# A change to a kernel

A Trainium2 kernel in raw Bass. Each change is traced through the code before it is run; then its result is given, and at the end why.

## The inputs

From the reference program:

~~~python
D_MODEL = 1024
BATCH = 1
SEQ = 256
DEPTH = 1
MLA_HEADS = 8
MLA_NOPE = 64
MLA_ROPE = 32
MLA_QK = MLA_NOPE + MLA_ROPE
MLA_V = 64
MLA_W = MLA_HEADS * MLA_V
MLA_Q_RANK = 256
MLA_KV_RANK = 128
ROPE_THETA = 10000.0
Q_BLOCK = 128
RWKV_HEADS = 8
RWKV_N = 64
RWKV_W = RWKV_HEADS * RWKV_N
DECAY_LORA = 64
AAA_LORA = 64
GATE_LORA = 128
MIX_W = MLA_W + RWKV_W
MLA_IN = MLA_Q_RANK + MLA_KV_RANK + MLA_ROPE
RWKV_IN = 3 * RWKV_W + DECAY_LORA + AAA_LORA + GATE_LORA
IN_W = MLA_IN + RWKV_IN
N_GROUPS = 4
EXPERTS_PER_GROUP = 8
N_EXPERTS = N_GROUPS * EXPERTS_PER_GROUP
TOP_K = 2
D_EXPERT = 256
NORM_EPS = 1e-6
LNX_EPS = 64e-5
DEPTH_2 = 2
A_HEADS = 8
A_NOPE = 64
A_ROPE = 32
A_KV_RANK = 128
A_V_DIM = 64
A_SCALE = (A_NOPE + A_ROPE) ** -0.5
IDX_HEADS = 8
IDX_DIM = 64
TOPK_MAX = 256
B_HEADS = 4
B_QK_DIM = 64
B_V_DIM = 2 * B_QK_DIM
C_HEADS = 16
C_GROUPS = 4
C_HPG = C_HEADS // C_GROUPS
C_DIM = 64
CMP_LEN = 32
CMP_STRIDE = 16
CMP_HIDDEN = 128
SEL_BLOCK = 64
SEL_TOPN = 16
def setup_inputs(seed=0):
    out = dict(first_inputs(seed))
    for name, value in second_inputs(seed + 1).items():
        if name != "x":
            out[name + "_2"] = value
    return out
def setup_inputs(seed=0):
    import zlib
    import numpy as np
    out = dict(_drawn_inputs(seed))
    spreads = {}
    factors = {'g_cq': 3.49,
     'rw_w2': 3.15,
     'rw_k_k': 4.184,
     'rw_k_a': 4.534,
     'rw_lnx_g': 2.893,
     'rw_lnx_b': 3.533,
     'b_group': 5.366,
     'b_expert': 4.38,
     'norm_mix_2': 5.955,
     'norm_ffn_2': 6.47,
     'norm_final_2': 8.102,
     'ev_kv_gain_2': 8.0,
     'ev_lambda_2': 7.837,
     'ev_subln_2': 8.0,
     'od_cmp_pe_2': 15.657}
    for name, (base, spread) in spreads.items():
        noise = np.random.default_rng([zlib.crc32(name.encode()), seed]).standard_normal(out[name].shape)
        drawn = base * np.exp(spread * noise) if base else spread * noise
        out[name] = __import__('jax').numpy.asarray(drawn.astype(out[name].dtype))
    for name, factor in factors.items():
        out[name] = (out[name] * factor).astype(out[name].dtype)
    return out
~~~

## The kernel

This version passes the check below. Parts that the changes do not touch are left out, as marked.

~~~python
import itertools
import math
from collections import namedtuple
from contextlib import ExitStack
import numpy as np
import concourse.bass as bass
from concourse import mybir
ALU = mybir.AluOpType
ACT = mybir.ActivationFunctionType
AX_X = mybir.AxisListType.X
F32 = mybir.dt.float32
BF16 = mybir.dt.bfloat16
F16 = mybir.dt.float16
I32 = mybir.dt.int32
P = 128
SEQ = 256
TT = SEQ // P
D = 1024
KC = D // P
# ... lines 20 to 34 left out
IN_W = MLA_IN + RW_IN
N_GROUPS, PER_GROUP = 4, 8
N_EXPERTS = N_GROUPS * PER_GROUP
D_EXPERT = 256
CAP = 32
# ... lines 40 to 52 stand in the diff
EVEN_SPLITS = [512, 256, 128, 32, 512, 64, 8, 512, 512, 512]
EVEN_IN = sum(EVEN_SPLITS)
TOP_KEYS = 64
ODD_SPLITS = [1024] + [256] * 6 + [48]
ODD_IN = sum(ODD_SPLITS)
# ... lines 58 to 64 left out
def shape_constants():
# ... lines 66 to 78 left out
    half = P // 2
    i, j = t[:, None], t[None, :]
    upto = (i <= j).astype(np.float32) - (i < half)
    before = (i < j).astype(np.float32) - (i < half)
# ... lines 83 to 87 left out
    for n in range(HALF_LEVELS + 1):
        b = 1 << n
        lev.append((r // (2 * b) == col // (2 * b)) & (r % (2 * b) < b) & (col % (2 * b) >= b))
# ... lines 91 to 110 left out
def stream(pe, into, still, moving, n):
    for _ in range(n):
# ... lines 113 to 116 left out
class Stage:
    def __init__(self, nc, name, names):
        self.nc, self.name, self.names = nc, name, names
    def __enter__(self):
        self.sems = [self.nc.alloc_semaphore(f"{self.name}_{n}") for n in self.names]
# ... lines 122 to 126 left out
class Held:
# ... lines 128 to 131 left out
    def take(self, name, names):
        own = [self.nc.alloc_semaphore(f"{name}_{n}") for n in names]
        self.sems.setdefault(name, []).extend(own)
        return own
# ... lines 136 to 147 left out
class Room:
    def __init__(self, flat):
        self.flat, self.at = flat, 0
    def take(self, shape, dtype=F32):
        n = math.prod(shape[1:])
        words = n if dtype == F32 else n // 2
        own = self.flat[:, self.at:self.at + words]
        self.at += words
        assert self.at <= self.flat.shape[1]
        if dtype != F32:
            own = own.bitcast(dtype)
        names = "abcdef"[:len(shape) - 1]
        return own.rearrange(f"p ({' '.join(names)}) -> p {' '.join(names)}", **dict(zip(names, shape[1:])))
class Projection:
    NAMES = ["gain_in", "w0_in", "w1_in", "recips", "rstd", "normed", "turned", "high_T", "low_T", "hi_ready", "lo_ready", "product",
             "moved", "norm_link"]
    def __init__(self, nc, name, ctx, con, src, gain, w, tiles, y, first, late=None, rooms=None, ready=None, psum=None, gcol=None):
        sb = lambda n, s, d=F32: ctx.enter_context(nc.sbuf_tensor(f"{name}_{n}", s, d))
        self.late, self.ready = late, ready
        big_sb = (lambda n, s, d=F32: rooms[n].take(s, d)) if rooms else sb
        self.nc, self.con, self.src, self.gain, self.w, self.tiles, self.y = nc, con, src, gain, w, tiles, y
        self.wt, self.first = first
        big = max(n for _, n in tiles)
        self.xn = ready if ready is not None else big_sb("xn", [P, TT, D])
# ... lines 172 to 178 left out
        if psum:
            self.pT, self.pY = psum
        else:
            self.pT = ctx.enter_context(nc.psum_tensor(f"{name}_pT", [P, 4, 512], F32))
            self.pY = ctx.enter_context(nc.psum_tensor(f"{name}_pY", [P, 2, TT, 512], F32))
    def take(self, sems):
        (self.gain_in, w0_in, w1_in, self.recips, self.rstd, self.normed, self.turned, self.high_T, self.low_T, self.hi_ready,
         self.lo_ready, self.product, self.moved, self.norm_link) = sems
        self.w_in = [w0_in, w1_in]
    def first_loads(self, sp):
        wv = self.w.rearrange("(p c) n -> p c n", p=P)
        for k, (at, n) in enumerate(self.tiles[:2]):
# ... lines 191 to 204 left out
        at, n = self.tiles[k]
        sp.wait_ge(self.lo_ready, k - 1)
        sp.dma_start(self.wt[:, k % 2, :, 0:n], self.w.rearrange("(p c) n -> p c n", p=P)[:, :, at:at + n]).then_inc(self.w_in[k % 2], 16)
    def high_part(self, act, k):
# ... lines 209 to 217 left out
        self.nc.scalar.activation(self.w_hi[:, k % 2, :, 0:n], self.wt[:, k % 2, :, 0:n], ACT.Copy,
# ... lines 219 to 224 left out
    def begin_act(self, act):
# ... lines 226 to 231 left out
        if self.ready is None:
# ... lines 233 to 235 left out
            self.nc.scalar.activation(self.xn[:, 1, :], self.src[:, 1, :], ACT.Copy,
# ... lines 237 to 240 left out
        for c in range(KC):
            act.wait_ge(self.turned, c // 2 + 1)
            self.nc.scalar.activation(self.sT_hi[:, c, :], self.pT[:, c // 2, c % 2 * SEQ:(c % 2 + 1) * SEQ], ACT.Copy,
# ... lines 244 to 306 left out
        at, n = self.tiles[k]
# ... lines 308 to 310 left out
class Following(Projection):
    NAMES = Projection.NAMES + ["squared", "rows_done"]
    def __init__(self, nc, name, ctx, con, src, xn, gain, w, tiles, y, first, rooms, psum, first_sums):
        super().__init__(nc, name, ctx, con, src, gain, w, tiles, y, first, rooms=rooms, ready=xn, psum=psum)
        self.first_sums = first_sums
        self.halves = ctx.enter_context(nc.sbuf_tensor(f"{name}_halves", [P, TT, 2], F32))
    def take(self, sems):
        super().take(sems[:-2])
        self.squared, self.rows_done = sems[-2:]
# ... lines 320 to 327 left out
    def norm_act(self, act, t):
        act.wait_ge(self.recips, t + 1)
        self.nc.scalar.activation(self.stats[:, 2, t:t + 1], self.stats[:, 1, t:t + 1], ACT.Sqrt, scale=float(D)).then_inc(self.rstd, 1)
# ... lines 331 to 372 left out
        at, n = self.tiles[k]
# ... lines 374 to 385 left out
class OutWeights:
    NAMES = ["wo0_in", "wo1_in", "wo2_in", "wo3_in", "wo_hi", "wo_lo"]
    def __init__(self, nc, room, w_out, slots, loads_at, highs_at, lows_at):
        self.nc, self.slots, self.loads_at, self.highs_at, self.lows_at = nc, slots, loads_at, highs_at, lows_at
        self.hi, self.lo = (room.take([P, KC, D], F16) for _ in range(2))
        self.source = w_out.rearrange("(c p) n -> p c n", p=P)
    def take(self, sems, whole):
        self.arrived, self.whole = sems[0:4], whole
        self.high, self.low = sems[4:6]
    def load(self, sp, c):
        slot = self.slots[c]
        if c >= 4:
            sp.wait_ge(self.low, max(b for b in range(c) if self.slots[b] == slot) + 1)
        sp.dma_start(self.whole[slot], self.source[:, c, :]).then_inc(self.arrived[slot], 16)
    def high_part(self, act, c):
        act.wait_ge(self.arrived[self.slots[c]], c // 4 * 16 + 16)
        self.nc.scalar.activation(self.hi[:, c, :], self.whole[self.slots[c]], ACT.Copy, scale=W_SCALE).then_inc(self.high, 1)
# ... lines 403 to 422 left out
def feed_forward(nc, ctx, sems, name, con, oT, out, rooms, pB, wt, first_in, first_rows, gain, n_blocks, w_gate, w_up, w_down, x, xn, freed,
                 start=(), following=None, last=None):
    NJ = D_EXPERT // P
# ... lines 426 to 433 left out
    gated, hidden = (late.take([P, 2, NJ * SEQ]) for _ in range(2))
# ... lines 435 to 442 left out
    pG, pU = pB[:, 0:2, :], pB[:, 2:4, :]
    pY = pB[:, 4:8, :].rearrange("p (t h) n -> p t (h n)", t=TT)
# ... lines 445 to 496 left out
    def scalar(act):
# ... lines 498 to 506 left out
        def gate_of(e, s):
            act.wait_ge(up_done, e + 3)
            act.wait_ge(hidden_ready, e + 1)
            nc.scalar.activation(gated[:, s, :], pG[:, s, :], ACT.Silu, scale=1.0 / W_SCALE).then_inc(silu_done, 1)
# ... lines 511 to 514 left out
        def hidden_high(e, s):
            act.wait_ge(hidden_ready, e + 3)
            copy(h_hi[:, s, :], hidden[:, s, :]).then_inc(hidden_hi, 1)
# ... lines 518 to 533 left out
        def norm(i):
            t = order[i]
            act.wait_ge(x_recips, i + 1)
            nc.scalar.activation(st[:, 2, t:t + 1], st[:, 1, t:t + 1], ACT.Sqrt, scale=float(D)).then_inc(x_roots, 1)
# ... lines 538 to 562 left out
        for t in range(TT):
# ... lines 564 to 567 left out
            if last:
# ... lines 569 to 573 left out
                nc.scalar.activation(end_st[:, 2, t:t + 1], end_st[:, 1, t:t + 1], ACT.Sqrt, scale=float(D)).then_inc(end_roots, 1)
                act.wait_ge(end_roots, t + 1)
                copy(x[:, t, 0:512], xn[:, t, 0:512], end_st[:, 2, t:t + 1]).then_inc(end_left, 1)
    def vector(dve):
# ... lines 578 to 587 left out
        def gate_by(e, s):
            dve.wait_ge(silu_done, e + 1)
            nc.vector.scalar_tensor_tensor(hidden[:, s, :], pU[:, s, :], 1.0 / W_SCALE, gated[:, s, :], ALU.mult,
                                           ALU.mult).then_inc(hidden_ready, 1)
# ... lines 592 to 594 left out
        def hidden_low(e, s):
            dve.wait_ge(hidden_hi, e + 1)
            less(h_lo[:, s, :], hidden[:, s, :], 1.0, h_hi[:, s, :]).then_inc(hidden_lo, 1)
# ... lines 598 to 606 left out
        def norm(i):
# ... lines 608 to 612 left out
            nc.vector.tensor_scalar(xn[:, t, 512:D], xn[:, t, 512:D], st[:, 2, t:t + 1], None, ALU.mult).then_inc(normed, 1)
# ... lines 614 to 619 left out
        def add_final(t, n):
            own = x[:, t, half_of(n)]
            dve.wait_ge(summed, 2 * t + n + 1)
            nc.vector.scalar_tensor_tensor(own, pY[:, t, half_of(n)], 1.0 / W_SCALE, own, ALU.mult, ALU.add).then_inc(x_final, 1)
# ... lines 624 to 626 left out
        def end_norm(t):
# ... lines 628 to 631 left out
            nc.vector.tensor_scalar(x[:, t, 512:D], xn[:, t, 512:D], end_st[:, 2, t:t + 1], None, ALU.mult).then_inc(end_right, 1)
        dve.sem_inc(hidden_ready, 2)
# ... lines 634 to 786 left out
MOE_NAMES = ["up0_in", "up1_in", "down0_in", "down1_in", "weight0_in", "weight1_in", "zeroed", "up_hi", "up_lo", "down_hi", "down_lo",
             "up_done", "silu_done", "hidden_ready", "hidden_hi", "hidden_lo", "down_done", "summed", "vlink", "x_turned", "pick_turned",
             "x_hi", "x_lo", "wT_out", "stored", "ring_in"]
X_ORDER = [(t, half) for half in range(2) for t in range(TT)]
def all_experts(nc, con, keep, w_gate, w_up, w_down, scratch, x, ring, slots, pB, sems, x_summed):
    (up0_in, up1_in, down0_in, down1_in, weight0_in, weight1_in, zeroed, up_hi, up_lo, down_hi, down_lo, up_done, silu_done,
     hidden_ready, hidden_hi, hidden_lo, down_done, summed, vlink, x_turned, pick_turned, x_hi, x_lo, wT_out, stored, ring_in) = sems
    up_in, down_in, weight_in = [up0_in, up1_in], [down0_in, down1_in], [weight0_in, weight1_in]
    NJ = D_EXPERT // P
    n_blocks = N_EXPERTS
    pairs = (n_blocks - 1) // 2
    gain, ident16 = keep.gain, keep.marks[:, 0:P]
    combine = lambda e: scratch[e].rearrange("(o n) -> o n", o=1).broadcast_to([P, SEQ])
    room = Room(ring.rearrange("p n c -> p (n c)"))
    w_up32, w_down32 = room.take([P, 2, 2, KC, D_EXPERT]), room.take([P, 2, 2, D])
    hT_hi, hT_lo = (room.take([P, KC, SEQ], F16) for _ in range(2))
    wT = room.take([P, SEQ])[0:N_EXPERTS]
    wu_hi, wu_lo = (room.take([P, 2, 2, KC, D_EXPERT], F16) for _ in range(2))
    wd_hi, wd_lo = (room.take([P, 2, NJ, D], F16) for _ in range(2))
    weight = room.take([P, 2, SEQ])
    gated, hidden = (room.take([P, 2, NJ * SEQ]) for _ in range(2))
    h_hi, h_lo = (room.take([P, 2, NJ * SEQ], F16) for _ in range(2))
    zeros = room.take([P, 512], F16)
    pG, pU = pB[:, 0:2, :], pB[:, 2:4, :]
    pY = pB[:, 4:8, :].rearrange("p (t h) n -> p t (h n)", t=TT)
    turned = lambda c: (pG, pU)[c // 4][:, c // 2 % 2, c % 2 * SEQ:(c % 2 + 1) * SEQ]
# ... lines 813 to 823 left out
    def sync(sp):
        def load(e, s):
# ... lines 826 to 828 left out
            sp.wait_ge(hidden_ready, e + 1)
# ... lines 830 to 832 left out
        for arrived in slots:
# ... lines 834 to 843 left out
    def scalar(act):
        def split_up(e, s, turn):
            act.wait_ge(up_in[s], turn * 32 + 32)
            act.wait_ge(up_done, e + 1)
            for m in range(2):
                ins = nc.scalar.activation(wu_hi[:, s, m, :, :], w_up32[:, s, m, :, :], ACT.Copy,
                                           scale=W_SCALE)
            ins.then_inc(up_hi, 1)
        def rest(e, s, turn):
            act.wait_ge(up_done, e + 3)
            act.wait_ge(hidden_ready, e + 1)
            nc.scalar.activation(gated[:, s, :], pG[:, s, :], ACT.Silu,
                                 scale=1.0 / W_SCALE).then_inc(silu_done, 1)
            act.wait_ge(down_done, e + 1)
            act.wait_ge(down_in[s], turn * 16 + 16)
            nc.scalar.activation(wd_hi[:, s, :, :], w_down32[:, s, :, :], ACT.Copy,
                                 scale=W_SCALE).then_inc(down_hi, 1)
            act.wait_ge(hidden_ready, e + 3)
            nc.scalar.activation(h_hi[:, s, :], hidden[:, s, :], ACT.Copy).then_inc(hidden_hi, 1)
        act.wait_ge(ring_in, 1)
        act.wait_ge(x_turned, 1)
        for c in range(KC):
            ins = nc.scalar.activation(hT_hi[:, c, :], turned(c), ACT.Copy, scale=gain[:, c:c + 1])
        ins.then_inc(x_hi, 1)
        blocks_with_next(act, split_up, rest)
    def vector(dve, ring_read):
        dve.wait_ge(ring_in, 1)
        nc.vector.memset(zeros[:], 0.0).then_inc(zeroed, 1)
        dve.sem_inc(hidden_ready, 2)
# ... lines 873 to 883 left out
        def rest(e, s, turn):
            dve.wait_ge(silu_done, e + 1)
            into = hidden[:, s, :]
            ins = nc.vector.scalar_tensor_tensor(into, pU[:, s, :], 1.0, gated[:, s, :], ALU.mult, ALU.mult)
# ... lines 888 to 891 left out
            nc.vector.tensor_tensor(into3, into3, by, ALU.mult).then_inc(hidden_ready, 1)
# ... lines 893 to 899 left out
        nc.vector.tensor_scalar(wT[:], pY[0:N_EXPERTS, 0, 0:SEQ], 1.0 / W_SCALE, None, ALU.mult).then_inc(wT_out, 1)
# ... lines 901 to 907 left out
        for t, half in X_ORDER:
            own = slice(half * 512, (half + 1) * 512)
            nc.vector.scalar_tensor_tensor(x[:, t, own], pY[:, t, own], 1.0 / W_SCALE, x[:, t, own], ALU.mult, ALU.add)\
                .then_inc(x_summed, 1)
    def tensor(pe):
        def all_sums(start, stop):
            for t in range(TT):
                for h in range(2):
                    ins = nc.tensor.matmul(pY[:, t, h * 512:(h + 1) * 512], zeros[:, 0:P], zeros[:],
                                           start=start, stop=stop, skip_group_check=True)
            return ins
        def up(e, s, turn):
            pe.wait_ge(up_lo, e + 3)
            for m, p in enumerate((pG, pU)):
# ... lines 922 to 929 left out
        def down(e, s, turn):
            pe.wait_ge(down_lo, e + 3)
            pe.wait_ge(hidden_lo, e + 1)
            for t in range(TT):
                for j in range(NJ):
                    at = j * SEQ + t * P
                    for h, w in ((h_hi, wd_hi), (h_hi, wd_lo), (h_lo, wd_hi)):
                        for half in range(2):
                            ins = nc.tensor.matmul(pY[:, t, half * 512:(half + 1) * 512],
# ... lines 939 to 944 left out
        for c in range(KC):
            for t in range(TT):
                for n, part in enumerate(keep.parts):
                    ins = nc.tensor.matmul(turned(c)[:, t * P:(t + 1) * P], part[:, t, c::KC], ident16, start=(n == 0),
                                           stop=(n == 1))
        ins.then_inc(x_turned, 1)
        for t in range(TT):
            ins = nc.tensor.transpose(pY[0:N_EXPERTS, 0, t * P:(t + 1) * P], keep.pick[:, t].rearrange("p g e -> p (g e)"),
# ... lines 953 to 970 left out
def ring_plan():
    last, times, plan = list(range(RING)), [1] * RING, [(n, 1, None) for n in range(RING)]
    for n in range(RING, N_LOADS):
        late = n >= N_LOADS - RING
        slot = min((at for at in range(RING) if not (late and at in (*WT_SLOTS, MIX_SLOT))), key=lambda at: last[at])
        times[slot] += 1
        plan.append((slot, times[slot], last[slot]))
        last[slot] = n
    return plan
def ring_load(views, slots, sources, n):
    turn, at = divmod(n, 3 * GROUP)
    kind, i = divmod(at, GROUP)
    width = D if kind == 2 else D_EXPERT
    slot = ring_plan()[n][0]
    return views[slot].rearrange("p (c n) -> p c n", n=width), sources[kind](turn * GROUP + i), slots[slot]
FEW_NAMES = ["used", "gathered", "h_ready", "pick_split", "slots_turned", "slots_ready", "silu_done", "hidden_ready", "hidden_turned",
             "hidT_ready", "y_left", "y_right", "scattered", "summed", "vlink", "weights_summed", "weighted", "half_down", "last_in",
             "selected"]
def few_experts(nc, con, keep, views, slots, sources, x, h, y, room, small, pB, sems, x_summed, xn_hi, xn_lo, select):
    (used, gathered, h_ready, pick_split, slots_turned, slots_ready, silu_done, hidden_ready, hidden_turned, hidT_ready, y_left, y_right,
     scattered, summed, vlink, weights_summed, weighted, half_down, last_in, selected) = sems
    NJ = D_EXPERT // P
# ... lines 993 to 1004 stand in the diff
    weight_sums = pY[:, 1, 1, 0:N_EXPERTS].rearrange("p (g e) -> p g e", e=GROUP)
    def sync(sp):
        for n in range(RING, N_LOADS - GROUP):
            sp.wait_ge(used, plan[n][2] // GROUP + 1)
            into, source, arrived = ring_load(views, slots, sources, n)
            sp.dma_start(into, source).then_inc(arrived, 16)
        for half in range(2):
            own = slice(half * 512, (half + 1) * 512)
            for n in range(N_LOADS - GROUP, N_LOADS):
                sp.wait_ge(used, plan[n][2] // GROUP + 1)
                into, source, arrived = ring_load(views, slots, sources, n)
                sp.dma_start(into[:, :, own], source[:, :, own]).then_inc(last_in if half else arrived, 16)
        sp.wait_ge(used, max(n for n in range(N_LOADS) if plan[n][0] in WT_SLOTS) // GROUP + 1)
    def scalar(act):
# ... lines 1019 to 1035 stand in the diff
                act.wait_ge(half_down, 1)
            act.wait_ge(weighted, 1)
            if g > 0:
                act.wait_ge(scattered, g)
            nc.scalar.activation(y[:, 0:512], pD[:, 0, :], ACT.Copy, scale=slot_weight[:, g:g + 1]).then_inc(y_left, 1)
    def vector(dve, weigh_experts):
# ... lines 1042 to 1049 left out
        def add_half(half):
            for t in range(TT):
                dve.wait_ge(summed, TT * half + t + 1)
                into = x[:, t, half * 512:(half + 1) * 512]
                nc.vector.tensor_tensor(into, into, pY[:, t, half, :], ALU.add).then_inc(x_summed, 1)
        keep_gathered(0)
        weigh_experts()
        for t in range(TT):
            select(t, GROUP, N_EXPERTS).then_inc(selected, 1)
        pick = keep.pick.rearrange("p t g e -> p t (g e)")
        link(nc.vector.tensor_copy(pick16[0][:], pick))
        nc.vector.tensor_tensor(pick16[1][:], pick, pick16[0][:], ALU.subtract).then_inc(pick_split, 1)
# ... lines 1062 to 1070 stand in the diff
            if g == 0:
                dve.wait_ge(weights_summed, 1)
                link(nc.vector.tensor_tensor(own_weights[:], weight_sums, con["set_rows"].unsqueeze(1).broadcast_to(
                    [P, N_SETS, GROUP]), ALU.mult))
                link(nc.vector.tensor_reduce(slot_weight[:], own_weights[:], AX_X, ALU.add))
                dve.sem_inc(weighted, 1)
# ... lines 1077 to 1081 left out
            if g > 0:
                dve.wait_ge(scattered, g)
            nc.vector.tensor_scalar(y[:, 512:D], pD[:, 1, :], slot_weight[:, g:g + 1], None, ALU.mult).then_inc(y_right, 1)
        add_half(1)
    def tensor(pe):
        ident = con["identity"]
        def gather(g):
            for b in range(2):
                for step, (n, t) in enumerate(((0, 0), (0, 1), (1, 0), (1, 1))):
                    if g == 0 and b == 0:
                        pe.wait_ge((xn_hi, xn_lo)[n], t + 1)
                    for c in range(4 * b, 4 * b + 4):
                        ins = nc.tensor.matmul(pD[:, b, (c % 4) * P:(c % 4 + 1) * P], keep.parts[n][:, t, c::KC],
                                               selects[:, t, g * P:(g + 1) * P], start=(step == 0 and c % 4 == 0),
                                               stop=(step == 3), skip_group_check=True)
                ins.then_inc(gathered, 1)
        def sum_weights():
            pe.wait_ge(pick_split, 1)
            for g in range(N_SETS):
                own = slice(g * GROUP, (g + 1) * GROUP)
                for t in range(TT):
                    for n, part in enumerate(pick16):
# ... lines 1104 to 1119 stand in the diff
                pe.wait_ge(slots[slot], 16 * times)
        def up_some(g, kind, into, experts):
            wait_slots(g, kind, experts)
            for c in range(KC):
                if kind == 0 and c % 4 == 0:
                    pe.wait_ge(h_ready, 2 * g + 1 + c // 4)
                for i in experts:
                    held = views[plan[(g * 3 + kind) * GROUP + i][0]]
                    ins = nc.tensor.matmul(into[i * CAP:(i + 1) * CAP, 0:D_EXPERT],
                                           h[:, c, i * CAP:(i + 1) * CAP],
                                           held[:, c * D_EXPERT:(c + 1) * D_EXPERT],
# ... lines 1131 to 1139 left out
        def down(g, halves=range(2)):
            for half in halves:
                for j in range(NJ):
                    for i in range(GROUP):
                        held = views[plan[(g * 3 + 2) * GROUP + i][0]]
                        at = j * D + half * 512
                        ins = nc.tensor.matmul(pD[i * CAP:(i + 1) * CAP, half, :], hidT[:, j, i * CAP:(i + 1) * CAP],
                                               held[:, at:at + 512], start=(j == 0), stop=(j == NJ - 1))
            return ins
# ... lines 1149 to 1155 stand in the diff
            return ins
        pe.wait_ge(selected, 1)
# ... lines 1158 to 1165 stand in the diff
                pe.wait_ge(hidT_ready, g)
            up(g, 0, pG)
            if g > 0:
                pe.wait_ge(hidden_ready, g)
            up(g, 1, pU)
            if g + 1 < N_SETS:
                if g == 0:
                    pe.wait_ge(selected, 1 + TT)
# ... lines 1174 to 1186 stand in the diff
            if g < LAST:
                down(g).then_inc(used, 1)
        for half in range(2):
# ... lines 1190 to 1195 stand in the diff
    p, tt, heads, d = x.shape
    half = d // 2
    flat = [tmp[:, n, 0:tt * heads * half].rearrange("p (t h d) -> p t h d", t=tt, h=heads) for n in range(4)]
    cos = cs[:, :, 0:half].unsqueeze(2).broadcast_to([p, tt, heads, half])
# ... lines 1200 to 1214 left out
class FirstTiles:
    def __init__(self, stack, nc, ring, more, keep):
        sb = lambda n, s: stack.enter_context(nc.sbuf_tensor(f"rw_{n}", s, F32))[:]
        room = Room(ring.rearrange("p n c -> p (n c)"))
# ... lines 1219 to 1230 left out
        self.spare = sb("mu_a", [P, RW_IN + TT * RW_W])
        spare = Room(self.spare)
        self.mu, self.a = spare.take([P, RW_IN]), spare.take([P, TT, RW_W])
        self.lora = more.take([P, 2, RW_W])
        self.sig, self.kkd = (more.take([P, TT, RW_W]) for _ in range(2))
        room = Room(keep)
        self.X64, self.XT64, self.A64, self.Ws = (room.take([P, TT, RW_H, HALF]) for _ in range(4))
        words = ring.rearrange("p n c -> p (n c)")
        early, later = Room(words[:, rest:rest + 2048]), Room(words[:, late:late + 5120])
        self.rooms = {"xn": early, "w_hi": later, "w_lo": later, "sT_hi": later, "sT_lo": Room(keep[:, 2048:3072])}
        self.sT = tuple(Room(keep[:, n * 1024:(n + 1) * 1024]).take([P, KC, SEQ], F16) for n in range(2))
# ... lines 1242 to 1273 left out
        at = lo - MLA_IN
        f, p = self.feat[:, :, lo:lo + n], self.prev[:, :, at:at + n]
        return [(p[1:SHIFT + 1], f[0:SHIFT]), (p[SHIFT + 1:P], f[SHIFT:P - 1]), (p[0:1, 1, :], f[P - 1:P, 0, :])]
def first_in(nc, con, x, w, m, wt, tokens, shift_in, low, marks, positions, identity, late):
# ... lines 1278 to 1281 left out
    with ExitStack() as ctx:
# ... lines 1283 to 1305 left out
        with Stage(nc, "in1", Projection.NAMES + side) as sems:
# ... lines 1307 to 1328 left out
            with nc.Block(no_gpsimd_drain=True) as block:
                @block.sync
                def _(sp):
# ... lines 1332 to 1352 left out
                def _(pool):
# ... lines 1354 to 1381 left out
                def _(act):
                    copy = lambda into, source, **how: nc.scalar.activation(into, source, ACT.Copy, **how)
# ... lines 1384 to 1455 left out
                def _(dve):
# ... lines 1457 to 1580 left out
                def _(pe):
# ... lines 1582 to 1656 left out
                    stream(T, pr.pY[:, 1, 0, :].rearrange("p (c s) -> p c s", s=SEQ), pr.sT_hi[:, 0, 0:P], pr.sT_hi[:, 0:2, :], 6)
# ... lines 1658 to 1665 left out
END_NAMES = ["vlink", "gate_exps", "xn_hi", "xn_lo", "flag_set", "x_summed", "end_squares", "end_recips", "end_roots", "rows_ready"]
V_LEVELS = 2
def first_mix(nc, con, m, out, low, shifted, x, wt, w, ring, views, expert, h, few_y, scratch, keep, held, old_done, following):
# ... lines 1669 to 1676 left out
    with ExitStack() as ctx:
# ... lines 1678 to 1689 left out
        pB = ctx.enter_context(nc.psum_tensor("rw_pB", [P, 8, 512], F32))
        wide = lambda n: work[:, n * TT * RW_W:(n + 1) * TT * RW_W].rearrange("p (t n) -> p t n", t=TT)
        decay, undo, before, tmp = (wide(n) for n in range(4))
# ... lines 1693 to 1701 left out
        half = lambda i: slice(HALF * i, HALF * (i + 1))
# ... lines 1703 to 1718 left out
        wo = [wt[:].rearrange("p s c n -> p (s c n)")[:, n * 2 * D:(n + 1) * 2 * D].rearrange("p (c n) -> p c n", c=2) for n in range(2)]
# ... lines 1720 to 1723 left out
        router, router_g = Room(wt[:].rearrange("p s c n -> p (s c n)")[:, 4 * D:]).take([P, 2, KC, N_EXPERTS]), sb("router_g", [P, KC, NL])
# ... lines 1725 to 1732 left out
        xn_hi16, xn_lo16 = keep.parts
# ... lines 1734 to 1743 left out
        end_sems, few_sems = held.take("end", END_NAMES), held.take("few", FEW_NAMES)
        moe_sems = [sem for name, sem in zip(FEW_NAMES, few_sems) if name not in ("selected", "half_down")]
        moe_sems += held.take("moe", MOE_NAMES[len(moe_sems):])
        slots = held.take("ring", [f"slot{n}" for n in range(RING)])
        (router_in, gains_made, wo0_in, wo1_in, wo_hi, wo_lo, mla_scaled, rw_done, mix_turned, sT_hi_out, sT_lo_out, out_done, x_added,
         x_squares, x_recips, x_roots, normed, xn_turned, xT_left, xT_right, routed, centred, gap, experts_chosen, counted) = tail_sems
        vlink, gate_exps, xn_hi, xn_lo, flag_set, x_summed, end_squares, end_recips, end_roots, rows_ready = end_sems
        small = Room(router_g[:].rearrange("p c n -> p (c n)"))
        selected, half_down = (few_sems[FEW_NAMES.index(n)] for n in ("selected", "half_down"))
        def select(t, lo, hi):
            shape = [P, TT, hi - lo, CAP] if t is None else [P, hi - lo, CAP]
            tiles = slice(None) if t is None else t
            kinds = ("p t e -> p t e", "p t (e n) -> p t e n") if t is None else ("p e -> p e", "p (e n) -> p e n")
            ids = con["slot_ids"].unsqueeze(1)
            ids = ids.unsqueeze(1) if t is None else ids
# ... lines 1759 to 1765 stand in the diff
            return eng.value_load(keep.crowded[:], min_val=0, max_val=1)
        (heads_turned, k_out, qr_out, v_scaled, scored, least, exped, probs_turned, probs_left, probs_right, summed, placed,
         mla_squares, mla_recips, mla_roots, v_mixed, kk_recips, kk_roots,
         sums, ends, exps, carried, fed, turned, out_a, small_done, small_out, off_v, off_p, x_new, xt_new, w_done,
         w_out, x_done, pair_done, pair_out, masked, xt_half, half_done, half_out, last_done, final_x, cleared, r_done,
         rhs_ready, u_done, u_ready, z_done, z_ready, y_done, recips, y_roots) = rw_sems
        def sync(sp):
# ... lines 1773 to 1782 left out
            sp.dma_start(keep.gain[:], cols(w["g_ffn"])).then_inc(router_in, 16)
            for n in (0, OWN_SLOT):
                into, source, arrived = ring_load(views, slots, expert, n)
                sp.dma_start(into, source).then_inc(arrived, 16)
            for n in EARLY_SLOTS:
                into, source, arrived = ring_load(views, slots, expert, n)
                sp.wait_ge(*{10: (ends, 1), 11: (turned, TT * HP)}[n])
                sp.dma_start(into, source).then_inc(arrived, 16)
# ... lines 1791 to 1797 stand in the diff
                if n == FIRST_HALF_SLOTS[0]:
                    sp.wait_ge(y_done, 1)
                if n == 3:
                    sp.wait_ge(y_done, TT)
                if n == 8:
# ... lines 1803 to 1809 left out
                if n == WT_SLOTS[0]:
                    sp.wait_ge(routed, TT)
                if n == MIX_SLOT:
                    sp.wait_ge(xn_lo, TT)
# ... lines 1814 to 1816 left out
            with sp.If(crowded < 1):
                few.sync(sp)
# ... lines 1819 to 1841 left out
        def tensor(pe):
# ... lines 1843 to 2142 left out
            with pe.If(crowded > 0):
                pe.wait_ge(xn_lo, TT)
# ... lines 2145 to 2147 left out
        def scalar(act):
# ... lines 2149 to 2192 left out
            def small(t):
# ... lines 2194 to 2259 left out
            def high_of(t):
                copy(xn_hi16[:, t, :], x[:, t, :], x_st[:, 2, t:t + 1]).then_inc(xn_hi, 1)
# ... lines 2262 to 2297 left out
            for n, (t, half_no) in enumerate(X_ORDER):
# ... lines 2299 to 2302 left out
                act.wait_ge(x_summed, n + 1)
# ... lines 2304 to 2309 left out
        def vector(dve):
# ... lines 2311 to 2494 left out
            def low_part_of(t):
                dve.wait_ge(xn_hi, t + 1)
                vec.tensor_tensor(xn_lo16[:, t, :], out[:, t, :], xn_hi16[:, t, :], ALU.subtract).then_inc(xn_lo, 1)
# ... lines 2498 to 2548 left out
            vec.tensor_scalar(keep.crowded[:], fullest[0:1, :], float(CAP), None, ALU.is_gt).then_inc(flag_set, 1)
            link(vec.scalar_tensor_tensor(at_place[:], so_far, 1.0, chosen[:], ALU.add, ALU.mult))
            select(None, 0, GROUP).then_inc(selected, 1)
# ... lines 2552 to 2583 left out
        take = room.take
# ... lines 2585 to 2767 left out
        half = lambda b, n: sc[:, b, n * SEQ:(n + 1) * SEQ]
# ... lines 2769 to 2840 left out
def even_attention(nc, ctx, sems, con, y, e, low, outT, out, room, pB, kb_out, lam_summed, moved, tiles_split, take_eight, choose, project_first, start):
# ... lines 2842 to 2861 left out
    def scalar(act):
# ... lines 2863 to 2873 left out
        def left_of_one(u):
# ... lines 2875 to 2877 left out
            nc.scalar.activation(ET[:, u % 2, 0, :], pT[:, 0, 0:NCOL], ACT.Copy).then_inc(probs_left, 1)
        def right(u):
# ... lines 2880 to 2882 left out
            nc.scalar.activation(ET[:, u % 2, 1, :], pT[:, 1, 0:NCOL], ACT.Copy).then_inc(probs_right, 1)
        def high(u):
            act.wait_ge(summed, u + 1)
            into = dT[:, u, :] if is_diff(u) else outT[0][:, u - 4, :]
            nc.scalar.activation(into, pO[:, u % 2, 0:SEQ], ACT.Copy).then_inc(high_out, 1)
# ... lines 2888 to 2910 left out
        nc.scalar.activation(outT[0][:, 4:8, :], dT[:], ACT.Copy).then_inc(high_out, 1)
# ... lines 2912 to 3097 left out
        take = room.take
# ... lines 3099 to 3107 left out
def odd_in(nc, pr, out, con, x, y, o, rooms, pB, side_sems, end_free, weights_free, rest_free, pe_emb, w1, w2):
# ... lines 3109 to 3113 left out
    inner.at = rooms["untouched"]
# ... lines 3115 to 3156 left out
    def scalar(act):
# ... lines 3158 to 3162 left out
        for k in range(n_tiles):
# ... lines 3164 to 3180 left out
            if k == 4:
                for c in ODD_HIGHS[k]:
                    out.high_part(act, c)
                act.wait_ge(hidden, 1)
# ... lines 3185 to 3252 left out
    def tensor(pe):
# ... lines 3254 to 3261 left out
        def compress(n):
            if n < CMP_LEN:
# ... lines 3264 to 3267 left out
                if n == CMP_LEN - 1:
                    ins.then_inc(hidden, 1)
# ... lines 3270 to 3312 left out
def sparse_attention(nc, ctx, sems, con, y, o, low, outT, out, room, pB, made, cleared, project_first, start):
# ... lines 3314 to 3343 left out
    def scalar(act):
# ... lines 3345 to 3355 left out
        def right(u):
# ... lines 3357 to 3359 left out
            nc.scalar.activation(ET[:, u % 2, 1, :], pT[:, 1, 0:NCOL], ACT.Copy).then_inc(probs_right, 1)
        def high(n):
            act.wait_ge(summed, 2 * n + (2 if n else 3))
            nc.scalar.activation(outT[0][:, n, :], pO[:, n % 2, 0:SEQ], ACT.Copy).then_inc(high_out, 1)
# ... lines 3364 to 3566 left out
def hybrid_kernel(nc, a, out):
# ... lines 3568 to 3572 left out
    with ExitStack() as ctx:
        sb = lambda n, s, d=F32: ctx.enter_context(nc.sbuf_tensor(n, s, d))
        x = sb("x", [P, TT, D])
        mix = sb("mix", [P, TT, D])
        con_t = {n: sb("con_" + n, list(a[n].shape)) for n in CONSTANTS if n not in FIRST_CONSTANTS}
        con = {n: t[:] for n, t in con_t.items()}
# ... lines 3579 to 3590 left out
        with ExitStack() as inner:
            sbi = lambda n, s, d=F32: inner.enter_context(nc.sbuf_tensor(n, s, d))
            rows = lambda m: (lambda e: m[e].rearrange("(p c) n -> p c n", p=P))
            expert = (rows(w["w_gate"]), rows(w["w_up"]), rows(w["w_down"]))
            kept = sbi("kept", [P, 4096])[:]
            parts = tuple(Room(kept[:, n * 1024:(n + 1) * 1024]).take([P, TT, D], F16) for n in range(2))
            selects = Room(kept[:, 2048:3072]).take([P, TT, N_EXPERTS * CAP], F16)
            h = Room(kept[:, 3072:]).take([P, KC, P])
            marks = sbi("marks", [P, 3 * P], F16)
            keep = Kept(sbi("moe_gain", [P, KC]), sbi("pick", [P, TT, N_GROUPS, PER_GROUP]), sbi("crowded", [1, 1], I32), selects, parts, marks)
            with ExitStack() as few:
                ring = few.enter_context(nc.sbuf_tensor("ring", [P, CORE + 2, 2 * D], F32))[:]
                ahead = few.enter_context(nc.sbuf_tensor("ahead", [P, 2 * D], F32))[:]
                flat_wt = wt[:].rearrange("p s c n -> p (s c n)")
                views = [ahead] + [ring[:, n, :] for n in (*range(9), CORE, CORE + 1, *range(9, CORE))] + \
                    [flat_wt[:, n * 2 * D:(n + 1) * 2 * D] for n in range(2)] + [mix[:].rearrange("p t n -> p (t n)")]
                with ExitStack() as layer1:
                    tail = Room(ring[:, CORE:, :].rearrange("p n c -> p (n c)"))
                    m = FirstTiles(layer1, nc, ring[:, 0:CORE, :], tail, kept)
                    few_y = layer1.enter_context(nc.sbuf_tensor("rw_few_y", [P, D], F32))[:]
                    masks = Room(few_y)
                    more = {n: masks.take(list(a[n].shape)) for n in FIRST_CONSTANTS[0:2]}
                    more[FIRST_CONSTANTS[2]] = Room(mix[:].rearrange("p t n -> p (t n)")).take(list(a[FIRST_CONSTANTS[2]].shape))
# ... lines 3614 to 3619 stand in the diff
            return lambda e: m[layer].rearrange("(p c) n -> p c n", p=P)[:, :, bass.ds(e * D_EXPERT, D_EXPERT)]
        def block_loads(name, layer):
            return [(block_of(wt, n), up_of(m, layer)(0), arrived_of[name])
                    for n, m in enumerate((a["ffn_w_gate_2"], a["ffn_w_up_2"]))]
        def ffn_of(layer):
            down = lambda m: (lambda e: m[layer].rearrange("(e p c) n -> e p c n", p=P, c=2)[e])
            return (a["norm_ffn_2"][layer], D_FF // D_EXPERT, up_of(a["ffn_w_gate_2"], layer), up_of(a["ffn_w_up_2"], layer),
                    down(a["ffn_w_down_2"]))
        with ExitStack() as later:
            field = later.enter_context(nc.sbuf_tensor("field", [P, WORDS_T + 3 * WORDS_W + WORDS_L], F32))
            edges = list(itertools.accumulate((WORDS_T, WORDS_W, WORDS_L, WORDS_W), initial=0)) + [WORDS_T + 3 * WORDS_W + WORDS_L]
            region = lambda n, lo=0: Room(field[:, edges[n] + lo:edges[n + 1]])
            T_, A_, L_, B_, C_ = range(5)
            made = region(T_)
            oT = tuple(made.take([P, KC, SEQ], F16) for _ in range(2))
            pB = later.enter_context(nc.psum_tensor("later_pB", [P, 8, 512], F32))
            with ExitStack() as ctx2:
# ... lines 3637 to 3646 left out
                def middle_layers():
# ... lines 3648 to 3650 left out
                    ea_room = Room(field[:, edges[L_] + even_room.at:edges[L_ + 1]])
# ... lines 3652 to 3661 left out
                    spare = Room(field[:, edges[L_] + even_room.at + ea_words:edges[L_ + 1]])
                    early = Room(field[:, edges[L_] + even_room.at:edges[L_] + even_room.at + 2 * D])
                    out_weights.take(out_sems, [inner.take([P, D]), spare.take([P, D])] + [early.take([P, D]) for _ in range(2)])
                    ffn_sems = held.take("ffn2", FFN_NAMES)
                    ea_sem = lambda n: ea_sems[EA_NAMES.index(n)]
                    odd_inner = Room(field[:, edges[L_] + odd_room.at:edges[L_ + 1]])
# ... lines 3668 to 3683 left out
                    in3, in3_pool = odd_in(nc, pr_odd, odd_weights, con, x, y_odd, o, odd_rooms, pB, in3_sems,
                                           (ea_sem("low_out"), 5), (ffn_sem("up_lo"), D_FF // D_EXPERT + 2), (ffn_sem("summed"), 2 * TT),
                                           w["od_cmp_pe_2"], w["od_cmp_w1_2"], w["od_cmp_w2_2"])
                    odd_weights.take(odd_out_sems, [odd_wide.take([P, D]) for _ in range(2)] + [odd_inner.take([P, D]) for _ in range(2)])
# ... lines 3688 to 3690 left out
                def last_layer():
# ... lines 3692 to 3697 left out
                    nsa_room = Room(field[:, edges[L_] + odd_room.at:edges[L_ + 1]])
# ... lines 3699 to 3710 left out
                with nc.Block(no_gpsimd_drain=True) as block:
                    @block.gpsimd
                    def _(pool):
# ... lines 3714 to 3719 left out
                        nc.clear_and_free_semaphores(held.take_back(("end", "few", "moe", "ring")))
# ... lines 3721 to 3729 left out
                    def _(sp):
# ... lines 3731 to 3739 left out
                    def _(act):
# ... lines 3741 to 3750 left out
                    def _(dve):
# ... lines 3752 to 3762 left out
                    def _(pe):
# ... lines 3764 to 3784 left out
def kernel(**inputs):
# ... lines 3786 to 3794 left out
    out = nc.dram_tensor("out", (1, SEQ, D), F32, kind="ExternalOutput").ap()
    hybrid_kernel(nc, aps, out)
    return run_bass_kernel_spmd(nc, [feeds], core_ids=[0]).results[0]["out"]
~~~

## The check

Each version is built for the chip and then run in the instruction-level simulator with its race detector on. The run must end, and the outputs must be finite and agree with the reference within bounds. A version can fail by a data race, a semaphore race, a deadlock, NaN or inf, wrong values, a read of memory that it has not written, or a refusal by the build. The simulator fills memory that was never written with NaN and refuses most reads of bytes that still belong to an earlier tile.

## Change 1, to the kernel above

~~~diff
--- before.py
+++ after.py
@@ -40,13 +40,14 @@
 GROUP = P // CAP
 N_SETS = N_EXPERTS // GROUP
 CORE = 14
-RING = 21
+RING = 22
 N_LOADS = 3 * N_EXPERTS
 WT_SLOTS = (17, 18)
 EARLY_SLOTS = (10, 11)
-MIX_SLOT, OWN_SLOT = 19, 20
+MIX_SLOT, OWN_SLOT, SPARE_SLOT = 19, 20, 21
 FEAT_SLOTS, FIRST_HALF_SLOTS = (5, 6), (1, 2)
 EARLIER_SLOTS = (OWN_SLOT,) + EARLY_SLOTS + FEAT_SLOTS + FIRST_HALF_SLOTS
+LATER_SLOTS = (*range(12, WT_SLOTS[0]), SPARE_SLOT, *WT_SLOTS, MIX_SLOT)
 LNX_EPS = 64e-5
 HALF = 64
 HALF_LEVELS = 5
@@ -993,12 +994,13 @@
     plan = ring_plan()
     gain, selects = keep.gain, keep.selects
     ident16 = keep.marks[:, 0:P]
-    into_tokens = room.take([P, N_SETS, SEQ])
-    gated, hidden = (room.take([P, D_EXPERT]) for _ in range(2))
+    into_tokens = room.take([P, SEQ])
+    hidden = room.take([P, D_EXPERT])
     hidT = room.take([P, NJ, P])
     pick16 = [small.take([P, TT, N_EXPERTS], F16) for _ in range(2)]
     own_weights, slot_weight = small.take([P, N_SETS, GROUP]), small.take([P, N_SETS])
     pG, pU, pD = pB[:, 0, :], pB[:, 1, :], pB[:, 2:4, :]
+    turned_slots = pG[:, D_EXPERT:]
     pY = pB[:, 4:8, :].rearrange("p (t h) n -> p t h n", t=TT)
     GATED, UPPED, DOWNED = 1, 2, 3
     LAST = N_SETS - 1
@@ -1019,17 +1021,15 @@
         for g in range(N_SETS):
             act.wait_ge(used, 3 * g + GATED)
             if g > 0:
-                act.wait_ge(hidden_ready, g)
-            nc.scalar.activation(gated[:], pG[:, 0:D_EXPERT], ACT.Silu).then_inc(silu_done, 1)
-            if g == 0:
-                for b in range(4):
-                    act.wait_ge(slots_turned, b + 1)
-                    nc.scalar.activation(
-                        into_tokens[:, 2 * b:2 * b + 2, :].rearrange("p g n -> p (g n)"),
-                        pY[:, b // 2, b % 2, :], ACT.Copy).then_inc(slots_ready, 1)
+                act.wait_ge(hidden_turned, g)
+            nc.scalar.activation(hidden[:], pG[:, 0:D_EXPERT], ACT.Silu).then_inc(silu_done, 1)
             act.wait_ge(hidden_turned, g + 1)
             nc.scalar.activation(hidT[:].rearrange("p j n -> p (j n)"), pG[:, D_EXPERT:2 * D_EXPERT],
                                  ACT.Copy).then_inc(hidT_ready, 1)
+            act.wait_ge(slots_turned, g + 1)
+            if g > 0:
+                act.wait_ge(scattered, g)
+            nc.scalar.activation(into_tokens[:], turned_slots, ACT.Copy).then_inc(slots_ready, 1)
             if g < LAST:
                 act.wait_ge(used, 3 * g + DOWNED)
             else:
@@ -1062,9 +1062,7 @@
         for g in range(N_SETS):
             dve.wait_ge(used, 3 * g + UPPED)
             dve.wait_ge(silu_done, g + 1)
-            if g > 0:
-                dve.wait_ge(hidden_turned, g)
-            nc.vector.tensor_tensor(hidden[:], pU[:, 0:D_EXPERT], gated[:],
+            nc.vector.tensor_tensor(hidden[:], pU[:, 0:D_EXPERT], hidden[:],
                                     ALU.mult).then_inc(hidden_ready, 1)
             if g + 1 < N_SETS:
                 keep_gathered(g + 1)
@@ -1104,16 +1102,11 @@
                         ins = nc.tensor.matmul(weight_sums[:, g, :], selects[:, t, g * P:(g + 1) * P], part[:, t, own],
                                                start=(t == 0 and n == 0), stop=(t == TT - 1 and n == 1))
             ins.then_inc(weights_summed, 1)
-        def turn_slots():
-            for n in range(N_SETS):
-                if n == N_SETS - 2:
-                    pe.wait_ge(weighted, 1)
-                for t in range(TT):
-                    at = (n % 2) * SEQ + t * P
-                    ins = nc.tensor.matmul(pY[:, n // 4, n // 2 % 2, at:at + P], selects[:, t, n * P:(n + 1) * P],
-                                           ident16, start=True, stop=True)
-                if n % 2:
-                    ins.then_inc(slots_turned, 1)
+        def turn_slots(g):
+            for t in range(TT):
+                ins = nc.tensor.matmul(turned_slots[:, t * P:(t + 1) * P], selects[:, t, g * P:(g + 1) * P], ident16, start=True,
+                                       stop=True)
+            ins.then_inc(slots_turned, 1)
         def wait_slots(g, kind, experts=range(GROUP)):
             for i in experts:
                 slot, times, _ = plan[(g * 3 + kind) * GROUP + i]
@@ -1149,7 +1142,7 @@
         def scatter(g, half):
             pe.wait_ge((y_left, y_right)[half], g + 1)
             for t in range(TT):
-                ins = nc.tensor.matmul(pY[:, t, half, :], into_tokens[:, g, t * P:(t + 1) * P], y[:, half * 512:(half + 1) * 512],
+                ins = nc.tensor.matmul(pY[:, t, half, :], into_tokens[:, t * P:(t + 1) * P], y[:, half * 512:(half + 1) * 512],
                                        start=(g == 0), stop=(g == LAST), skip_group_check=True)
                 if g == LAST:
                     ins.then_inc(summed, 1)
@@ -1158,8 +1151,7 @@
         gather(0)
         for g in range(N_SETS):
             if g > 0:
-                if g == 1:
-                    pe.wait_ge(slots_ready, 4)
+                pe.wait_ge(slots_ready, g)
                 for half in range(2):
                     ins = scatter(g - 1, half)
                 ins.then_inc(scattered, 1)
@@ -1174,13 +1166,13 @@
                 gather(g + 1)
             if g == 0:
                 sum_weights()
-                turn_slots()
             pe.wait_ge(hidden_ready, g + 1)
             for j in range(NJ):
                 ins = nc.tensor.transpose(pG[:, D_EXPERT + j * P:D_EXPERT + (j + 1) * P],
                                           hidden[:, j::NJ], ident)
             ins.then_inc(hidden_turned, 1)
             pe.wait_ge(hidT_ready, g + 1)
+            turn_slots(g)
             if g + 1 < N_SETS:
                 pe.wait_ge(h_ready, 2 * g + 4)
             wait_slots(g, 2)
@@ -1190,6 +1182,7 @@
             if half == 1:
                 pe.wait_ge(last_in, 16 * GROUP)
             down(LAST, [half]).then_inc(half_down, 1)
+            pe.wait_ge(slots_ready, N_SETS)
             scatter(LAST, half)
     return Engines(sync, scalar, vector, tensor)
 def rope(link, eng, x, cs, tmp):
@@ -1759,7 +1752,7 @@
             return nc.vector.tensor_tensor(keep.selects[:, tiles, lo * CAP:hi * CAP].rearrange(kinds[1], n=CAP),
                                            at_place[:, tiles, lo:hi].unsqueeze(len(shape) - 1).broadcast_to(shape),
                                            ids.broadcast_to(shape), ALU.is_equal)
-        few = few_experts(nc, con, keep, views, slots, expert, x, h, few_y, Room(m.spare), small, pB, few_sems, x_summed, xn_hi, xn_lo, select)
+        few = few_experts(nc, con, keep, views, slots, expert, x, h, few_y, Room(m.spare[:, 2 * D:]), small, pB, few_sems, x_summed, xn_hi, xn_lo, select)
         every_expert = all_experts(nc, con, keep, *expert, scratch, x, ring, slots, pB, moe_sems, x_summed)
         def if_few(eng):
             eng.wait_ge(flag_set, 1)
@@ -1791,7 +1784,7 @@
             for n in range(2):
                 sp.wait_ge(wo_lo, 2 * n + 2)
                 sp.dma_start(wo[n], wov[:, 2 * n + 4:2 * n + 6, :]).then_inc(wo_in[n], 16)
-            for n in (*FEAT_SLOTS, *FIRST_HALF_SLOTS, *(n for n in range(1, RING) if n not in EARLIER_SLOTS)):
+            for n in (*FEAT_SLOTS, *FIRST_HALF_SLOTS, *(n for n in range(1, 12) if n not in EARLIER_SLOTS), *LATER_SLOTS):
                 into, source, arrived = ring_load(views, slots, expert, n)
                 if n == FEAT_SLOTS[0]:
                     sp.wait_ge(u_done, 1)
@@ -3614,6 +3607,7 @@
                     late = {n: (t, a[n]) for n, t in (con | more).items() if n != "identity"}
                     first_in(nc, con, x, w, m, wt, tokens(a["x"][0]), arrived_of["shift"], low, marks, a["positions"], a["identity"], late)
                     views.append(layer1.enter_context(nc.sbuf_tensor("own_slot", [P, 2 * D], F32))[:])
+                    views.append(m.spare[:, 0:2 * D])
                     mixing, mixing_pool = first_mix(nc, con | more, m, mix, low, (arrived_of["shift"], 4 * 3 * 16), x, wt, w, ring, views,
                                                     expert, h, few_y, scratch, keep, held, old_done, following)
         def up_of(m, layer):
~~~

### Trace

1. The hunks in order.
 - Constants: `RING` goes 21 to 22, with a new `SPARE_SLOT` 21 and a new load order `LATER_SLOTS`.
 - `few_experts` tiles: `into_tokens` shrinks to `[P, SEQ]`, `gated` goes, and `turned_slots` is columns 256:512 of PSUM bank 0 (`pG`).
 - Scalar loop: Silu writes `hidden`, and one `into_tokens` copy is made per set. Semaphores: `hidden_turned`, `slots_turned`, `scattered`, `slots_ready`.
 - Vector loop: the product is in place in `hidden`, and the `hidden_turned` wait is removed.
 - Tensor: `turn_slots(g)` runs per set into bank 0, `scatter` drops its `g` index, and the `slots_ready` waits become `g` and `N_SETS`.
 - First mix: the `room` passed to `few_experts` is `m.spare[:, 2 * D:]`, the sync loads follow `LATER_SLOTS`, and, before `first_mix` is called, `views` gains `m.spare[:, 0:2 * D]`.

2. Do the tiles fit in the smaller room? `self.spare = sb("mu_a", [P, RW_IN + TT * RW_W])` has 1792 + 1024 = 2816 words, taking `RW_IN` as the reference's 3·512+64+64+128. Before the change, 2048 + 256 + 256 + 256 = 2816 words were used. Now the slice holds 2816 − 2048 = 768, and `into_tokens` 256, `hidden` 256 and `hidT` 2·128 = 256 take 768. The assertion `self.at <= self.flat.shape[1]` holds with equality. The slot is words 0:2048 and the tiles are 2048:2816, so they are disjoint.

3. Is view 21 really the spare one? `ahead` is 0, ring 0 to 8 are 1 to 9, the two tail tiles are 10 and 11, ring 9 to 13 are 12 to 16, `wt` gives 17 and 18, and `mix` is 19. `own_slot` is appended as 20 and the spare as 21, before `first_mix` is called. Load 21 is turn 1, offset 9, so kind 2, expert i = 1. It has width 1024, and 2048 words become `[P, 2, 1024]`. That matches the view.

4. Is every load below 22 issued once? The early parts issue 0, 20, 10, 11. The loop issues 5, 6, 1, 2, then 3, 4, 7, 8, 9 from `range(1, 12)`, then 12 to 16, 21, 17, 18, 19. That is all 22, in the former order with 21 inserted. The few path continues at `range(RING, N_LOADS - GROUP)`, so load 22 comes next.

5. Can the new plan ask for an impossible `used`? Loads 22 to 73 go round the 22 slots. Load 66 goes to slot 0 and load 73 to slot 7. From 74 on, slots 17, 18 and 19 are excluded: 74 to 82 take 8 to 16, 83 takes 20, 84 takes 21, and 85 to 95 take 0 to 10. Load 95 waits for use 76, so `used` ≥ 20, which is set 6, kind 1, ahead of the last down. The highest load in a `wt` slot is at most 73, a wait of at most 19. All are reachable. The split loads 92 to 95 still give 16 on `arrived` and 64 in total on `last_in`.

6. Do the three users of bank 0 overlap? PE writes the gate product to columns 0:256, ACT reads it after `used` ≥ 3g+1, and DVE raises `hidden_ready` only after `silu_done`. The transposes wait for `hidden_ready` g+1, so the Silu read is over. `turn_slots(g)` stands after `pe.wait_ge(hidT_ready, g + 1)`, which is incremented by ACT's copy of the same columns. ACT reads the turned slots after `slots_turned` g+1. The next PE write to bank 0 is `up(g + 1, 0, pG)`, below `pe.wait_ge(slots_ready, g)` with g one higher. Between these PE writes only `pD` and `pY`. The Trainium skill's PSUM page makes two engines on one bank and quadrant an error even at disjoint columns; these waits separate each pair.

7. Does a start flag destroy a sum in bank 0? That page says a first matmul clears bits over the whole bank, not data. Each `turn_slots` matmul is `start=True, stop=True` with a single 128-deep contraction, and the gate sums are finished and read. Nothing is still accumulating there. Operands are fp16 selections and fp16 identity, with fp32 output; the values are 0 and 1.

8. Is `hidden` safe when shared by ACT, DVE and PE? At g = 0 ACT writes it after `used` ≥ 1, DVE multiplies after `silu_done` ≥ 1, and PE transposes after `hidden_ready` ≥ 1. At g = 3 ACT first waits for `hidden_turned` ≥ 3, after set 2's transposes. DVE's removed wait is carried by `silu_done` ≥ 4, which follows that ACT wait. Input and output have identical elements, with one input in PSUM and one in SBUF, so the overlap is elementwise and legal.

9. Is `into_tokens` overwritten while in use? ACT at g waits for `scattered` ≥ g, raised by the last matmul of `scatter(g - 1)`. For g = 1 that scatter runs at the top of PE iteration 1 after `slots_ready` ≥ 1. For the last set, ACT's copy follows `scattered` ≥ 7, and PE's final `scatter(LAST, half)` waits for `slots_ready` ≥ 8. Contents match the set each time.

10. Can these waits form a cycle? At g = 0 PE transposes, waits for `hidT_ready` 1 (ACT needs only `hidden_turned` 1), turns the slots and goes on to the down product. ACT copies the slots, then waits for `used` 3. At g = 4 ACT needs `scattered` 4, given at the top of PE's iteration 4. That needs `y_left` 4 and `y_right` 4, from ACT's and DVE's previous turn. At g = 7 `turn_slots(7)` precedes the final loop, ACT then waits for `half_down`, and PE raises it before asking for `slots_ready` 8. No cycle.

11. Removing the old `turn_slots` also removed `pe.wait_ge(weighted, 1)`. Could `scatter(0)` hit the bank of `weight_sums` while DVE reads it? `scatter(0)` waits for `y_left` 1, and ACT issues that copy after `act.wait_ge(weighted, 1)`. DVE's increment follows its linked reads. Closed by that chain. The accumulator banks now get their first start from `scatter(0)`, with `start=(g == 0)`.

12. Are the bytes under slot 21 free when the DMA lands? They are `m.mu` and the first 256 words of `m.a`. The former code wrote its expert tiles there only in the expert phase; now the load is issued after slot 16. The same sync queue passed `u_done` ≥ 1 and `y_done` ≥ TT before it (the latter at n = 3), and the unseen waits at n = 8 and after. The shift factors and `a` feed the scan whose results raise `y_done`. The last readers of `mu` and `a` are in lines left out, so this rests on those waits; no printed line uses these bytes later in the mix.

13. The crowded branch waits over `slots`, which is built with `range(RING)`, and uses only `ring`, so the extra view does not alias its room. One more semaphore is taken; the total cannot be formed from the printed lines.

14. Weighing: no printed chain fails. The riskiest new access is the DMA into `m.spare[:, 0:2 * D]`, behind `sp.wait_ge(y_done, TT)` as far as printed; a race there is the main remaining possibility. The next riskiest, the reuse of bank 0, is closed by `pe.wait_ge(slots_ready, g)`. The forecast is that the version passes.

Verdict before the run: it passes the check (chance of passing: 82 in 100).

### Result

The version passed the check. It also gave the right result on a Trainium2 chip.

## Why change 1 passed

A near version failed with a data race:

~~~text
PsumBankConflict: PSUM bank conflict (core 0): DVE READ(rw_pB) and the earlier PE WRITE(rw_pB) both use PSUM bank 1, partitions 0-31, and nothing orders them: the earlier instruction is PE instruction #1448 and engine DVE is only synchronized with PE instructions through #1446.
Prior Instruction I-5759 :  PE Matmult out=[dt.float32@rw_pB_set+896:[[4096, 128], [1, 128]]] in=[dt.float16@marks_set:[[384, 128], [1, 128]], dt.float16@kept_set+5120:[[8192, 128], [1, 128]]] start_tensor_calc=True stop_tensor_calc=True tile_size=(128, 128) tile_position=(0, 0)  update:S[few_slots_turned]++1
[cut]
~~~

From that version to this one:

~~~diff
--- before.py
+++ after.py
@@ -1001,5 +1001,5 @@
     own_weights, slot_weight = small.take([P, N_SETS, GROUP]), small.take([P, N_SETS])
     pG, pU, pD = pB[:, 0, :], pB[:, 1, :], pB[:, 2:4, :]
-    turned_slots = pU[:, D_EXPERT:]
+    turned_slots = pG[:, D_EXPERT:]
     pY = pB[:, 4:8, :].rearrange("p (t h) n -> p t h n", t=TT)
     GATED, UPPED, DOWNED = 1, 2, 3
@@ -1024,11 +1024,11 @@
                 act.wait_ge(hidden_turned, g)
             nc.scalar.activation(hidden[:], pG[:, 0:D_EXPERT], ACT.Silu).then_inc(silu_done, 1)
+            act.wait_ge(hidden_turned, g + 1)
+            nc.scalar.activation(hidT[:].rearrange("p j n -> p (j n)"), pG[:, D_EXPERT:2 * D_EXPERT],
+                                 ACT.Copy).then_inc(hidT_ready, 1)
             act.wait_ge(slots_turned, g + 1)
             if g > 0:
                 act.wait_ge(scattered, g)
             nc.scalar.activation(into_tokens[:], turned_slots, ACT.Copy).then_inc(slots_ready, 1)
-            act.wait_ge(hidden_turned, g + 1)
-            nc.scalar.activation(hidT[:].rearrange("p j n -> p (j n)"), pG[:, D_EXPERT:2 * D_EXPERT],
-                                 ACT.Copy).then_inc(hidT_ready, 1)
             if g < LAST:
                 act.wait_ge(used, 3 * g + DOWNED)
@@ -1161,5 +1161,4 @@
                 pe.wait_ge(hidden_ready, g)
             up(g, 1, pU)
-            turn_slots(g)
             if g + 1 < N_SETS:
                 if g == 0:
@@ -1174,4 +1173,5 @@
             ins.then_inc(hidden_turned, 1)
             pe.wait_ge(hidT_ready, g + 1)
+            turn_slots(g)
             if g + 1 < N_SETS:
                 pe.wait_ge(h_ready, 2 * g + 4)
@@ -1183,6 +1183,5 @@
                 pe.wait_ge(last_in, 16 * GROUP)
             down(LAST, [half]).then_inc(half_down, 1)
-            if half == 0:
-                pe.wait_ge(slots_ready, N_SETS)
+            pe.wait_ge(slots_ready, N_SETS)
             scatter(LAST, half)
     return Engines(sync, scalar, vector, tensor)
~~~

The delicate place is where the per-set `turn_slots(g)` writes PSUM. In the near version `turned_slots = pU[:, D_EXPERT:]` put it in bank 1, and the call came directly after `up(g, 1, pU)`. DVE's product reads `pU[:, 0:D_EXPERT]` in that bank and waits only for `used` and `silu_done`, neither of which follows the turn, so nothing ordered it against the turn.

The message fits set 0, t = 1: output offset 896 is 512 + 256 + 128, and input offset 5120 is 4096 + 1024. DVE was ordered only through PE instruction #1446, while the write was #1448. The part of the message shown does not include DVE's instruction; the read named is likely that product.

The passing version uses `pG[:, D_EXPERT:]` in bank 0, after `pe.wait_ge(hidT_ready, g + 1)`. ACT raises that after its Silu and its `hidT` copy, bank 0's two earlier reads. ACT's `hidT` copy had to move ahead of its `slots_turned` wait, or the two engines would wait on each other (not run). ACT's later slot copy is covered by `pe.wait_ge(slots_ready, g)` before the next gate product.

The deciding rule is bank exclusivity, whatever the columns. It comes from the message and the PSUM skill page.

The trace in hindsight. The forecast was right. Step 6 decided it: it ordered PE's bank 0 writes against ACT's reads through `hidT_ready` and `slots_ready`, and named the rule that disjoint columns do not help. No step that carries the forecast is false, but the last sentence of step 11 is wrong for one bank: `sum_weights` already issues `start` matmuls in the bank of `pY[:, 1, 1, :]` before `scatter(0)`, which does no harm because `scatter(0)` starts afresh there. Recounted: 2816 − 2048 = 768 words; load 95 waits for use 76, so `used` ≥ 20; `last_in` reaches 64.

Step 14 put the DMA into `m.spare[:, 0:2 * D]` first and bank 0 second; the near version's failure was a bank conflict over the turn's placement. Step 12 rested on left-out readers of `mu` and `a`, and step 13 left the semaphore total open. The passing run raises no fault at either, and the chip result was right too. Step 11 relied on `link`, whose body is not printed.

To carry over. When a matmul result is moved into spare columns of a PSUM bank already in use, list every engine that reads any column of that bank, and find the wait that orders each read before the new write and the new read before the next write.
